# A change to a kernel

A Trainium2 kernel in Tile. Each change is traced through the code before it is run; then its result is given, and at the end why.

## The inputs

From the reference program:

~~~python
D_MODEL = 2048
BATCH = 1
SEQ = 512
DEPTH = 1
RMS_EPS = 1e-6
PLE_DIM = 256
SSD_HEAD_DIM = 64
SSD_INNER = D_MODEL
SSD_HEADS = SSD_INNER // SSD_HEAD_DIM
SSD_GROUPS = 4
SSD_STATE = 128
SSD_BC = SSD_GROUPS * SSD_STATE
SSD_CHUNK = 256
CONV_K = 4
CONV_CH = SSD_INNER + 2 * SSD_BC
POOL_WINDOWS = (2, 4, 8, 16)
POOL_WIDTH = D_MODEL
POOL_GROUPS = len(POOL_WINDOWS)
POOL_GROUP_W = POOL_WIDTH // POOL_GROUPS
ATTN_PATTERNS = ((128, 1), (512, 4), (2048, 16))
ATTN_HEAD_DIM = 128
ATTN_HEADS_PER_GROUP = 4
ATTN_HEADS = ATTN_HEADS_PER_GROUP * len(ATTN_PATTERNS)
ATTN_QKV_W = ATTN_HEADS * ATTN_HEAD_DIM
ATTN_OUT = ATTN_HEADS_PER_GROUP * ATTN_HEAD_DIM
ATTN_BLOCK = 128
N_BRANCHES = 3
IN_SIZES = (SSD_INNER, CONV_CH, SSD_HEADS,
            POOL_WIDTH, POOL_WIDTH,
            ATTN_QKV_W, ATTN_QKV_W, ATTN_QKV_W,
            ATTN_OUT,
            N_BRANCHES * D_MODEL)
N_IN = sum(IN_SIZES)
IN_SPLITS = tuple(int(s) for s in np.cumsum(IN_SIZES)[:-1])
~~~

The reference program's inputs, by name, type and shape:

~~~text
x: float32 [1, 512, 2048]
p: float32 [1, 1, 512, 256]
norm_g: float32 [1, 2048]
w_in: float32 [1, 2048, 20512]
conv_w: float32 [1, 4, 3072]
conv_b: float32 [1, 3072]
dt_bias: float32 [1, 32]
a_log: float32 [1, 32]
d_skip: float32 [1, 32]
ssd_norm_g: float32 [1, 2048]
w_br_ssd: float32 [1, 2048, 2048]
pool_w: float32 [1, 4, 512, 512]
pool_scale: float32 [1, 2048]
w_br_pool: float32 [1, 2048, 2048]
q_norm_g: float32 [1, 128]
k_norm_g: float32 [1, 128]
w_br_attn: float32 [1, 512, 2048]
w_out: float32 [1, 2048, 2048]
ple_norm_g: float32 [1, 2048]
w_ple_gate: float32 [1, 2048, 2048]
w_ple_proj: float32 [1, 256, 2048]
~~~

## The kernel

This version passes the check below. Parts that the changes do not touch are left out, as marked.

~~~python
from collections import deque
from contextlib import ExitStack
import concourse.bass as bass
import concourse.tile as tile
from concourse import mybir
from concourse.masks import make_identity
from concourse._compat import with_exitstack
F32 = mybir.dt.float32
F32R = mybir.dt.float32r
AF = mybir.ActivationFunctionType
ALU = mybir.AluOpType
AX = mybir.AxisListType
PSUM = bass.MemoryType.PSUM
DRAM = bass.MemoryType.DRAM
L = 512
D = 2048
NT = 52
EPS = 1e-6
NEG = -3e38
SCALE = 128.0 ** -0.5
Z_SSD, XBC, BM, CM, DT = 0, 2048, 4096, 4608, 5120
U_POOL, Z_POOL, QO, KO, VO, Z_ATT, GATES = 5152, 7200, 9248, 10784, 12320, 13856, 14368
# ... lines 23 to 25 left out
def hybrid_kernel(ctx: ExitStack, tc: tile.TileContext, x, p, norm_g, w_in, conv_w, conv_b, dt_bias, a_log,
# ... lines 27 to 29 left out
    V, A, G, PE = nc.vector, nc.scalar, nc.gpsimd, nc.tensor
    x, out = x[0], out[0]
    p, w_in, conv_w = p[0, 0], w_in[0], conv_w[0]
    w_br_ssd, pool_w, w_br_pool, w_br_attn = w_br_ssd[0], pool_w[0], w_br_pool[0], w_br_attn[0]
    w_out, w_ple_gate, w_ple_proj = w_out[0], w_ple_gate[0], w_ple_proj[0]
    const = ctx.enter_context(tc.tile_pool(name="const", bufs=1))
    big = ctx.enter_context(tc.tile_pool(name="big", bufs=2))
    wp = ctx.enter_context(tc.tile_pool(name="wp", bufs=3))
    psum = ctx.enter_context(tc.tile_pool(name="psum", bufs=3, space=PSUM))
    dram = ctx.enter_context(tc.tile_pool(name="dram", bufs=1, space=DRAM))
    held = {"stack": ctx.enter_context(ExitStack())}
    held["tp"] = held["stack"].enter_context(tc.tile_pool(name="tp", bufs=NT))
    def swap(name, as_=None):
        held["stack"].close()
        held["stack"] = ctx.enter_context(ExitStack())
        if name == "tp":
            held["tp"] = held["stack"].enter_context(tc.tile_pool(name="tq", bufs=NT))
        else:
            held["sp"] = held["stack"].enter_context(tc.tile_pool(name="sp", bufs=1))
    ctx.enter_context(tc.manual_schedule())
    def T(name="t", dtype=F32):
        return held["tp"].tile([128, L], dtype, name=name, tag="t")
    def PS():
        return psum.tile([128, L], F32, name="ps", tag="s", bufs=2)
    def PG():
# ... lines 55 to 61 stand in the diff
            try:
                next(q[0])
                return
            except StopIteration:
                q.popleft()
    def tick():
# ... lines 68 to 75 stand in the diff
            yield
    plan, raws, parts = [], {}, {}
    state = {"dma": 0, "split": 0}
    EARLY = 6
    def load(n):
        while state["dma"] <= n and state["dma"] < len(plan):
            if callable(plan[state["dma"]]):
                if "sp" not in held:
                    return
                plan[state["dma"]]("load")
            else:
                src, k, c = plan[state["dma"]]
                t = wp.tile([128, k, c], F32, name="raw", tag="raw", bufs=3)
                nc.sync.dma_start(out=t, in_=src.rearrange("(k p) c -> p k c", p=128))
                raws[state["dma"]] = t
            state["dma"] += 1
    def split(n):
        while state["split"] <= n and state["split"] < len(plan):
            i = state["split"]
            if callable(plan[i]) and "sp" not in held:
# ... lines 96 to 101 stand in the diff
                _, k, c = plan[i]
            if c == 32:
                hl = wp.tile([128, k, 2 * c], F32R, name="hi", tag="hi")
                A.copy(hl[:, :, 0:c], r)
                V.tensor_sub(hl[:, :, c:], r, hl[:, :, 0:c].bitcast(F32))
                parts[i] = hl
            else:
# ... lines 109 to 114 stand in the diff
                plan[i]("done")
            state["split"] += 1
            load(i + 3)
    jobs = []
    def product(ps, lh, ll, rh, rl, first, last):
        PE.matmul(ps, lhsT=lh, rhs=rh, start=first, stop=False)
        PE.matmul(ps, lhsT=lh, rhs=rl, start=False, stop=False)
        PE.matmul(ps, lhsT=ll, rhs=rh, start=False, stop=last)
    def job_a(w, c0, kn, xk, evac, pre=None, post=None):
        es = []
        for e in range(kn // 2):
            plan.append((w[e * 256:(e + 1) * 256, c0:c0 + L], 2, L))
            es.append(len(plan) - 1)
        def run():
            ps = {}
            for e, idx in enumerate(es):
                split(idx + (1 if idx < 4 else 2))
                hi, lo = parts.pop(idx)
                for t in range(4):
                    if e == 0:
                        ps[t] = PG()
                    for k in range(2):
                        kt = 2 * e + k
                        xh, xl = xk(kt, t)
                        product(ps[t], xh, xl, hi[:, k], lo[:, k], kt == 0, kt == kn - 1)
                if e == len(es) - 1:
                    for t in range(4):
                        evac(t, ps[t])
                    if post:
                        post()
                tick()
        jobs.append((pre, run))
    def job_b(w, c0, kn, xk, evac, pre=None, post=None, tiles=2):
        es = []
        for e in range(kn // 4):
            plan.append((w[e * 512:(e + 1) * 512, c0:c0 + tiles * 128], 4, tiles * 128))
            es.append(len(plan) - 1)
        def run():
            ps = {}
            for e, idx in enumerate(es):
                split(idx + 2)
                hi, lo = parts.pop(idx)
                for n in range(tiles):
                    if e == 0:
                        ps[n] = PG()
                    for k in range(4):
                        kt = 4 * e + k
                        xh, xl = xk(kt)
                        product(ps[n], hi[:, k, rows(n)], lo[:, k, rows(n)], xh, xl, kt == 0, kt == kn - 1)
                if e == len(es) - 1:
                    for n in range(tiles):
                        evac(n, ps[n])
                    if post:
                        post()
                tick()
        jobs.append((pre, run))
    def hook(f):
        jobs.append((f, lambda: None))
# ... lines 173 to 180 left out
    def make_left():
        sp = held["sp"]
        for n in ("S1", "S2", "S3", "S4"):
            SC[n] = tuple(sp.tile([128, 8, 256], F32R, name=n + "hl"[i], tag=n + "hl"[i]) for i in range(2))
        def part(i, name):
            return HT[i][:, 8 * (name[2] == "2") + q0:8 * (name[2] == "2") + q0 + 4,
                         256 * (name[1] == "2"):256 * (name[1] == "2") + 256].bitcast(F32)
        for q0 in (0, 4):
# ... lines 189 to 205 stand in the diff
            r = e * 256 + (1024 if n in "cd" else 0)
            c = c0 + (L if n in "bd" else 0)
            return w_in[r:r + 256, c:c + L].rearrange("(k p) c -> p k c", p=128)
        def fetch(n, e, small):
            if small:
                t = held["sp"].tile([128, 2, L], F32, name="rs", tag="rs", bufs=2)
            else:
                t = wp.tile([128, 2, L], F32, name="raw", tag="raw", bufs=3)
# ... lines 214 to 246 stand in the diff
        passes.append([(entry("a", e, (("a", False),)), entry("T2", e, (("b", True), ("d", False))),
                        entry("T3", e, ())) for e in range(4)])
# ... lines 249 to 277 stand in the diff
        def run():
            for es, names in zip(passes, lefts):
                for e in range(4):
                    for idx, name in zip(es[e], names):
                        split(idx + 2)
                        hi, lo = parts.pop(idx)
                        if e == 0:
                            ps[name] = ps.pop("L11") if name == "L12" else [PG(), PG()]
                        for t in range(2):
                            for k in range(2):
                                kt = 2 * e + k
                                xh, xl = left(name, kt, t)
                                first, last = e == 0 and k == 0 and name != "L12", e == 3 and k == 1
# ... lines 291 to 297 left out
    ident = const.tile([128, 128], F32, name="ident")
    make_identity(nc, ident)
    cols = const.tile([128, 188], F32, name="cols")
    SG, PSC, PLG, CB, QK, CW, DSK = 0, 16, 32, 48, 72, 76, 172
# ... lines 302 to 308 left out
    ss16, rt16 = sm(16), sm(16)
    ss16b, rt16b = sm(16), sm(16)
    scr16, scr16b = sm(16), sm(16)
    def rsqrt(dst, src, tmp, inv_n):
        V.tensor_scalar(src, src, inv_n, EPS, op0=ALU.mult, op1=ALU.add)
# ... lines 314 to 319 left out
    def split_to(hi, lo, src):
        A.copy(hi, src)
        V.tensor_sub(lo, src, hi.bitcast(F32))
    def split_scaled(hi, lo, ps, col):
        A.activation(hi, ps, AF.Identity, scale=col)
        V.scalar_tensor_tensor(lo, ps, col, hi.bitcast(F32), op0=ALU.mult, op1=ALU.subtract)
# ... lines 326 to 341 left out
    def load_columns():
        va, vb = T("va"), T("vb")
        V.memset(va[0:80, 0:128], 0.0)
        for o, ap, n in ((SG, ssd_norm_g, 16), (PSC, pool_scale, 16), (PLG, ple_norm_g, 16), (CB, conv_b, 24),
                         (QK, q_norm_g, 1), (QK + 1, k_norm_g, 1)):
            G.dma_start(out=va[o:o + n, 0:128], in_=ap[0].rearrange("(r c) -> r c", c=128))
        G.dma_start(out=vb[0:96, 0:128], in_=conv_w.rearrange("k (r c) -> (k r) c", c=128))
# ... lines 349 to 356 stand in the diff
        V.tensor_copy(cols[:, 0:76], ps[:, 0:76])
        V.tensor_copy(cols[:, CW:CW + 96], ps[:, 128:224])
        V.tensor_mul(cols[:, QK + 2:QK + 3], cols[:, QK:QK + 1], cols[:, QK + 1:QK + 2])
    def col(o):
        return cols[:, o:o + 1]
# ... lines 362 to 368 stand in the diff
            PE.matmul(ps[:, 0:128], lhsT=ident, rhs=ident, start=True, stop=True)
    def start():
        grow = T("grow")
        nc.sync.dma_start(out=grow[0:4], in_=norm_g.rearrange("o (r c) -> (o r) c", c=L))
        pt = load_p()
        load(0)
# ... lines 375 to 385 left out
        for kt in range(2):
            ps = PS()
            for t in range(4):
                c = (t % 2) * 256 + kt * 128
                PE.transpose(ps[:, rows(t)], pt[t // 2][:, c:c + 128], ident)
            pT[kt] = T("ph", F32R), T("pl", F32R)
            split_to(*pT[kt], ps)
        split(0)
        g_rows(0)
        g_rows(1)
        for j in range(2, 4):
# ... lines 397 to 402 stand in the diff
            A.activation(sq, xt[t][j], AF.Square, accum_out=ss16[:, 4 * t + j:4 * t + j + 1])
    def x_scale(t):
        V.tensor_reduce(rt16b[:, t:t + 1], ss16[:, 4 * t:4 * t + 4], axis=AX.X, op=ALU.add)
        rsqrt(rt16[:, t:t + 1], rt16b[:, t:t + 1], scr16[:, t:t + 1], 1.0 / D)
        for j in range(4):
            if j >= 2:
                G.tensor_scalar(xt[t][j], xt[t][j], rt16[:, t:t + 1], 1.0, op0=ALU.mult, op1=ALU.mult)
# ... lines 410 to 437 left out
    def hk(kt):
        return HT[0][:, kt], HT[1][:, kt]
    def hkt(kt, t):
        return HT[0][:, kt, rows(t)], HT[1][:, kt, rows(t)]
    def ple_evac(j):
        def f(t, ps):
            o = T("ple")
            if t % 4:
                V.tensor_copy(o, ps)
            else:
                A.copy(o, ps)
            nc.sync.dma_start(out=ple_d[rows(t), j * L:(j + 1) * L], in_=o)
        return f
    hook(start)
    hook(lambda: (x_sq(0), split(1), x_scale(0), x_sq(1)))
    hook(lambda: tasks.append(x_norm()))
# ... lines 454 to 478 stand in the diff
        m = T("mask")
        masks["t"] = m
        G.memset(m, 0.0)
        G.affine_select(out=m[:, 0:128], in_=m[:, 0:128], compare_op=ALU.is_ge, fill=NEG, base=0,
                        pattern=[[1, 128]], channel_multiplier=-1)
        G.affine_select(out=m[:, 128:256], in_=m[:, 128:256], compare_op=ALU.is_ge, fill=NEG, base=0,
                        pattern=[[-1, 128]], channel_multiplier=1)
        G.affine_select(out=m[:, 256:384], in_=m[:, 256:384], compare_op=ALU.is_ge, fill=NEG, base=0,
                        pattern=[[-1, 128]], channel_multiplier=1)
        v = m[:, 384:388]
        V.tensor_reduce(v, ident.rearrange("q (a c) -> q c a", c=4), axis=AX.X, op=ALU.max)
# ... lines 490 to 503 stand in the diff
            qv = raw[t].rearrange("q (h d) -> q h d", h=4)
            V.tensor_mul(qv, qv, rt[:, 4 * t:4 * t + 4][:, :, None].to_broadcast([128, 4, 128]))
        yield
        yield
        r = DIL[gi]
        for h in range(4):
            ps = PS()
# ... lines 511 to 517 left out
            if is_k:
                A.activation(ov, iv, AF.Identity, scale=col(QK + 2))
            else:
                A.copy(ov, iv)
# ... lines 522 to 529 stand in the diff
            oo[gi, h] = T("o")
        for b in range(4):
            wide = gi == 0 and b > 0
            kw = 256 if wide else 128
            nh = L // kw
            k0 = (b - 1) * 128 if wide else b * 128
# ... lines 536 to 543 left out
            for z in range(4 // nh):
# ... lines 545 to 550 left out
                ev = e.rearrange("q (h k) -> q h k", h=nh)
# ... lines 552 to 581 left out
            for h in range(4):
                if gi == 0:
                    ov, iv = oo[gi, h][:, rows(b)], ps[:, rows(h)]
                else:
                    ov, iv = oo[gi, h].rearrange("q (i r) -> q r i", r=4)[:, b], ps[:, rows(h)]
                if h % 2:
                    V.tensor_copy(ov, iv)
# ... lines 589 to 596 stand in the diff
    st_more = const.tile([128, 64], F32, name="st_more")
# ... lines 598 to 635 stand in the diff
        for gi in range(3):
            r = DIL[gi]
            for s in range(2):
                ps = PS()
                for b in range(4):
                    PE.transpose(ps[0:4, rows(b)], stat[gi][s][:, 4 * b:4 * b + 4], ident)
                o = T("st")
# ... lines 643 to 652 left out
        for gi in range(3):
# ... lines 654 to 658 left out
        V.tensor_add(z[0:4], z[0:4], rw[1, 1][0:4])
        V.tensor_add(z[0:4], z[0:4], rw[2, 1][0:4])
        for i in range(4):
            V.reciprocal(z[0:4, rows(i)], z[0:4, rows(i)])
            yield
        for gi in range(3):
            V.tensor_mul(rw[gi, 0][0:4], rw[gi, 0][0:4], z[0:4])
# ... lines 666 to 696 stand in the diff
    def dt_prep():
        d0 = T("dt0")
        dts["bias"], dts["a"] = d0[:, 0:32], d0[:, 32:64]
        dts["d0"] = d0
        for o, ap in ((0, dt_bias), (32, a_log)):
            nc.sync.dma_start(out=d0[:, o:o + 32], in_=row_bcast(ap, 32))
        A.activation(dts["a"], dts["a"], AF.Exp)
        c = T("tri")
        dts["c"] = c
        G.memset(c, 1.0)
# ... lines 707 to 718 stand in the diff
        dec, etot, t1, t2 = (d2[:, rows(i)] for i in range(4))
        t3, t4 = d0[:, rows(1)], d0[:, rows(2)]
        dts.update(dt=dt, acum=acum, ea=ea, dec=dec, etot=etot)
        yield
        yield
        ps = PS()
        for c in range(4):
            PE.transpose(ps[:, c * 64:c * 64 + 64], o[0:64, rows(c)], ident[0:64, 0:64])
        cv = lambda a: a.rearrange("q (c h) -> q c h", c=4)
        bc = lambda a: a[:, None, :].to_broadcast([128, 4, 32])
        pv = ps[:, 0:256].rearrange("q (c s h) -> q c s h", c=4, s=2)
        V.tensor_tensor(cv(t1), pv[:, :, 0], bc(dts["bias"]), op=ALU.add)
        V.tensor_tensor(cv(t1), pv[:, :, 1], cv(t1), op=ALU.add)
        V.scalar_tensor_tensor(t2, t1, -1.0, t1, op0=ALU.mult, op1=ALU.max)
        A.activation(t2, t2, AF.Exp, scale=-1.0)
        yield
        V.tensor_scalar(t3, t2, 2.0, None, op0=ALU.add)
# ... lines 736 to 743 left out
        V.scalar_tensor_tensor(t4, t4, 1.0, t2, op0=ALU.add, op1=ALU.mult)
        V.tensor_scalar(t1, t1, 0.0, None, op0=ALU.max)
        V.scalar_tensor_tensor(dt, t4, 2.0, t1, op0=ALU.mult, op1=ALU.add)
# ... lines 747 to 749 left out
        ps = PS()
# ... lines 751 to 759 left out
        ps = PS()
        PE.transpose(ps[:, 0:128], acum, ident)
        PE.transpose(ps[:, 128:256], ea, ident)
        V.tensor_copy(t1, ps[:, 0:128])
        V.tensor_copy(t2, ps[:, 128:256])
# ... lines 765 to 772 stand in the diff
            for c in range(4):
                PE.transpose(ps[:, rows(c)], bt[:, rows(c)], ident)
            btok[j] = T("btok")
            A.copy(btok[j], ps)
            ps = PS()
            for c in range(4):
                PE.matmul(ps[:, rows(c)], lhsT=bt[:, rows(c)], rhs=ct[:, rows(c)], start=True, stop=True)
            cbm[j] = T("cbm")
            V.tensor_mul(cbm[j].rearrange("q (c l) -> q c l", c=4), ps.rearrange("q (c l) -> q c l", c=4),
                         dts["tri"][:, None, :].to_broadcast([128, 4, 128]))
            yield
# ... lines 784 to 800 left out
    def ssd_core(j, t0):
# ... lines 802 to 805 left out
        st = {}
# ... lines 807 to 829 left out
        for c in range(4):
# ... lines 831 to 863 left out
            for k in range(4):
                o = conv[4 * j + k][:, rows(c)]
                V.scalar_tensor_tensor(o, o, col(DSK + 4 * j + k), y[:, rows(k)], op0=ALU.mult, op1=ALU.add)
# ... lines 867 to 981 stand in the diff
        def u_evac(i):
            def f(n, ps):
                u[2 * i + n] = T("u")
                A.copy(u[2 * i + n], ps)
# ... lines 986 to 1004 left out
        def zp_evac(i):
            def f(n, ps):
                zp[2 * i + n] = T("zp")
                A.activation(zp[2 * i + n], ps, AF.Silu)
            return f
        def lin_evac(i):
            def f(n, ps):
# ... lines 1012 to 1038 stand in the diff
                MT[n] = big.tile([128, 16, L], F32R, name="m" + n, tag="H")
        yield
        for k in range(4):
            kt = 4 * j + k
            ps = PS()
            for t in range(4):
                PE.transpose(ps[:, rows(t)], m[t, j][:, rows(k)], ident)
            A.copy(MT["h"][:, kt], ps)
# ... lines 1047 to 1053 stand in the diff
        for t in range(4):
            xn[t, j] = T("xn")
            nc.sync.dma_start(out=xn[t, j], in_=x[rows(t), j * L:(j + 1) * L])
    def wo_evac(j):
        def f(t, ps):
            V.tensor_add(xn[t, j], xn[t, j], ps)
            sq = T("sq")
            A.activation(sq, xn[t, j], AF.Square, accum_out=ss16[:, 4 * t + j:4 * t + j + 1])
# ... lines 1062 to 1076 left out
    for j in range(4):
        job_a(w_out, j * L, 16, lambda kt, t: (MT["h"][:, kt, rows(t)], MT["l"][:, kt, rows(t)]), wo_evac(j),
              pre=lambda j=j: load_x(j), post=lambda j=j: tasks.append(xn_task(j)))
# ... lines 1080 to 1084 left out
    def gate_evac(j):
        def f(t, ps):
            last = j == 3 and t in (1, 3)
            n = 2 if j == 3 and t == 3 else 1
            w = L // n
            s = T("sg") if last else ps
            eng = G if j == 3 and t == 1 else V
            for i in range(n):
                c = slice(i * w, (i + 1) * w)
                A.activation(s[:, c], ps[:, c], AF.Sigmoid, scale=rt16[:, t:t + 1])
                eng.tensor_tensor(ple[t][:, c], s[:, c], ple[t][:, c], op=ALU.mult)
                eng.tensor_tensor(xn[t, j][:, c], xn[t, j][:, c], ple[t][:, c], op=ALU.add)
                (nc.sync if j == 3 else G).dma_start(out=out[rows(t), j * L + i * w:j * L + (i + 1) * w], in_=xn[t, j][:, c])
        return f
    for j in range(4):
        job_a(w_ple_gate, j * L, 16, lambda kt, t: (Xh[kt][:, rows(t)], Xl[kt][:, rows(t)]), gate_evac(j),
              pre=(lambda j=j: load_ple(j)))
    for pre, run in jobs:
# ... lines 1103 to 1109 stand in the diff
_OUTS = [((1, 512, 2048), 'float32')]
def kernel(**inputs):
    import numpy as _np
    import concourse.bacc as _bacc
    import concourse.tile as _tile
    from concourse import mybir as _mybir
    from concourse.bass_utils import run_bass_kernel_spmd as _run
    nc = _bacc.Bacc("TRN2", target_bir_lowering=False, num_devices=1)
    arrays, args = {}, []
    for name in _INS:
        a = _np.ascontiguousarray(inputs[name])
        arrays[f"in_{name}_dram"] = a
        args.append(nc.dram_tensor(f"in_{name}_dram", a.shape, _mybir.dt.from_np(a.dtype), kind="ExternalInput").ap())
    for i, (shape, dtype) in enumerate(_OUTS):
        dt = _mybir.dt.from_np(_np.dtype(dtype))
        args.append(nc.dram_tensor(f"out_{i}_dram", shape, dt, kind="ExternalOutput").ap())
# ... lines 1126 to 1130 left out
~~~

## The check

Each version is built for the chip and then run in the instruction-level simulator with its race detector on. The run must end, and the outputs must be finite and agree with the reference within bounds. A version can fail by a data race, a semaphore race, a deadlock, NaN or inf, wrong values, a read of memory that it has not written, or a refusal by the build. The simulator fills memory that was never written with NaN and refuses most reads of bytes that still belong to an earlier tile. Tile gives a tile its slot at its first write; tiles of one tag take their slots in the order in which the code first writes them, while other ready work may be reordered; a deadlock over slots is found when the kernel is built. The race detector takes semaphore waits and drains, with what follows from them, as order. Queue order serves between TensorE's matmuls and transposes, except in the row-tile case below; on another engine it does not order a compute instruction's write after an earlier compute instruction's read, whatever the distance. It also counts as data races, when nothing orders them, two engines on one PSUM bank and 32-partition quadrant, reads included; two matmuls from different row tiles of one tiling mode into one bank and quadrant; and two Pool instructions in which different Q7 cores both read or both write the same 16 partitions, the cores being counted from each operand's start partition. A wait on an engine's compute instruction covers its earlier compute instructions. Most reads of SBUF or PSUM bytes last written under another tensor's name are refused, padding included.

## Change 1, to the kernel above

~~~diff
--- before.py
+++ after.py
@@ -55,7 +55,7 @@
         return psum.tile([128, L], F32, name="pg", tag="g", bufs=6)
     def rows(t):
         return slice(t * 128, (t + 1) * 128)
-    tasks, other = deque(), deque()
+    tasks, other, third = deque(), deque(), deque()
     now = {"t": 0}
     def step(q):
         while q:
@@ -68,8 +68,12 @@
         now["t"] += 1
         step(tasks)
         step(other)
+        step(third)
     def flush():
-        while tasks or other:
+        while tasks:
+            tick()
+    def flush_all():
+        while tasks or other or third:
             tick()
     def fresh(t0, n):
         while now["t"] < t0 + n:
@@ -96,6 +100,7 @@
                 return
             load(i)
             if callable(plan[i]):
+                plan[i]("mix")
                 r, k, c = plan[i]("raw"), 2, L
             else:
                 r = raws.pop(i)
@@ -109,6 +114,8 @@
                 hi = wp.tile([128, k, c], F32R, name="hi", tag="hi")
                 lo = wp.tile([128, k, c], F32R, name="lo", tag="lo")
                 A.copy(hi, r)
+                if state["dma"] > i + 1 and callable(plan[i + 1]):
+                    plan[i + 1]("mix")
                 (G if 1 < i < EARLY else V).tensor_tensor(lo, r, hi.bitcast(F32), op=ALU.subtract)
                 parts[i] = (hi, lo)
             if callable(plan[i]):
@@ -189,17 +196,22 @@
             x = {}
             for n in ("L11", "L21", "L22", "L12"):
                 x[n] = sp.tile([128, 4, 256], F32, name="x4", tag="t2", bufs=4)
-                (G if n == "L12" else V).tensor_tensor(x[n], part(0, n), part(1, n), op=ALU.add)
+                V.tensor_tensor(x[n], part(0, n), part(1, n), op=ALU.add)
+                if n in ("L21", "L12"):
+                    yield
             x["S3"] = sp.tile([128, 4, 256], F32, name="x4", tag="rs", bufs=2)
             V.tensor_sub(x["S3"], x["L11"], x["L21"])
             V.tensor_add(x["L22"], x["L21"], x["L22"])
+            yield
             V.tensor_sub(x["L11"], x["L22"], x["L11"])
             V.tensor_sub(x["L12"], x["L12"], x["L11"])
+            yield
             for n, o in (("S2", "L11"), ("S3", "S3"), ("S4", "L12"), ("S1", "L22")):
                 h, l = (SC[n][i][:, q0:q0 + 4] for i in range(2))
                 A.copy(h, x[o])
                 V.tensor_sub(l, x[o], h.bitcast(F32))
-            yield
+                if n in ("S3", "S1"):
+                    yield
     def s_block(c0, evac):
         raw, ps, st = {}, {}, {}
         def src(n, e):
@@ -214,33 +226,26 @@
             nc.sync.dma_start(out=t, in_=src(n, e))
             raw[n, e] = t
         def entry(name, e, loads):
+            mixed = []
             def f(what):
                 if what == "load":
                     for n, small in loads:
                         fetch(n, e, small)
-                elif what == "raw":
+                elif what == "mix":
+                    if mixed:
+                        return
+                    mixed.append(1)
                     if name == "T2":
                         V.tensor_sub(raw["b", e], raw["d", e], raw["b", e])
                         t = held["sp"].tile([128, 2, L], F32, name="t2", tag="t2", bufs=4)
                         V.tensor_add(t, raw["b", e], raw["a", e])
-                        raw["T2", e], raw["T3", e] = t, raw.pop(("b", e))
-                        raw.pop(("a", e)), raw.pop(("d", e))
+                        raw["T2", e] = t
                     elif name == "T1":
                         V.tensor_sub(raw["d", e], raw["d", e], raw["T2", e])
-                        return raw["d", e]
                     elif name == "T4":
                         V.tensor_sub(raw["T2", e], raw["T2", e], raw["c", e])
-                        return raw["T2", e]
-                    return raw[name, e]
-                elif name in ("T3", "T1", "T4", "c"):
-                    raw.pop(({"T1": "d", "T4": "T2"}.get(name, name), e))
-                    if name == "T4":
-                        raw.pop(("c", e), None)
-            if name == "c":
-                keep = f
-                def f(what):
-                    if what != "done":
-                        return keep(what)
+                elif what == "raw":
+                    return raw[{"T3": "b", "T1": "d", "T4": "T2"}.get(name, name), e]
             plan.append(f)
             return len(plan) - 1
         passes = []
@@ -249,29 +254,27 @@
         passes.append([(entry("d", e, (("d", False),)), entry("T1", e, ())) for e in range(4)])
         passes.append([(entry("c", e, (("c", False),)), entry("T4", e, ())) for e in range(4)])
         lefts = (("L11", "S2", "S3"), ("S4", "S1"), ("L12", "L22"))
-        def tile_():
-            return held["sp"].tile([128, L], F32, name="st", tag="st", bufs=8)
         def after(name):
             for t in range(2):
                 p = ps[name][t]
                 if name == "L11":
-                    st["u2", t] = tile_()
+                    st["u2", t] = st_tile()
                     A.copy(st["u2", t], p)
                 elif name == "S2":
                     V.tensor_add(st["u2", t], st["u2", t], p)
                 elif name == "S3":
-                    st["u3", t] = tile_()
+                    st["u3", t] = st_tile()
                     V.tensor_add(st["u3", t], st["u2", t], p)
                 elif name == "S4":
                     V.tensor_add(st["u2", t], st["u2", t], p)
                 elif name == "S1":
-                    o = tile_()
+                    o = st_tile()
                     V.tensor_add(st["u2", t], st["u2", t], p)
                     V.tensor_add(o, st["u3", t], p)
                     evac(t, 1, st["u2", t], st["u2", t])
                     evac(2 + t, 1, o, o)
                 elif name == "L12":
-                    evac(t, 0, p, tile_())
+                    evac(t, 0, p, st_tile())
                 elif name == "L22":
                     V.tensor_sub(st["u3", t], st["u3", t], p)
                     evac(2 + t, 0, st["u3", t], st["u3", t])
@@ -349,8 +352,8 @@
         for i in range(2):
             G.dma_start(out=cols[64 * i:64 * i + 64, DSK:DSK + 16],
                         in_=bass.AP(tensor=d_skip.tensor, offset=d_skip.offset + i, ap=[[0, 64], [2, 16]]))
-        yield
-        yield
+        return va, vb
+    def turn_columns(va, vb):
         ps = PS()
         PE.transpose(ps[:, 0:76], va[0:76, 0:128], ident[0:76, 0:76])
         PE.transpose(ps[:, 128:224], vb[0:96, 0:128], ident[0:96, 0:96])
@@ -362,7 +365,7 @@
     Hh = big.tile([128, 16, L], F32R, name="hh", tag="H")
     Hl = big.tile([128, 16, L], F32R, name="hl", tag="H")
     HT = [Hh, Hl]
-    gb = []
+    gb, vab = [], []
     def warm(n):
         ps = PG()
         for _ in range(n):
@@ -397,6 +400,7 @@
             gb.append(T("gb"))
             G.dma_start(out=gb[j], in_=row_bcast(norm_g, L, j * L))
         load_xt(3)
+        vab.append(load_columns())
     def x_sq(t):
         for j in range(4):
             sq = T("sq")
@@ -454,25 +458,69 @@
     for j in range(4):
         job_a(w_ple_proj, j * L, 2, lambda kt, t: (pT[kt][0][:, rows(t)], pT[kt][1][:, rows(t)]), ple_evac(j))
     hook(flush)
+    hook(lambda: turn_columns(*vab.pop()))
     gate_d = dram.tile([3, L, D], F32, name="gate_d")
+    qkv_d = dram.tile([L, GATES - QO], F32, name="qkv_d")
+    bc_d = dram.tile([8, 128, L], F32, name="bc_d")
+    dt_d = dram.tile([64, L], F32, name="dt_d")
+    def st_tile():
+        return held["sp"].tile([128, L], F32, name="st", tag="st", bufs=8)
     def gate_evac(br, j):
         def f(t, half, src, o):
             A.activation(o, src, AF.Sigmoid)
             c = (j + half) * L
             nc.scalar.dma_start(out=gate_d[br, rows(t), c:c + L], in_=o)
         return f
+    def qkv_evac(c0):
+        def f(t, half, src, o):
+            if src is not o:
+                A.copy(o, src)
+            c = c0 - QO + half * L
+            nc.scalar.dma_start(out=qkv_d[rows(t), c:c + L], in_=o)
+        return f
     def enter():
         swap("sp")
-        load(state["split"])
-        split(state["split"])
         tasks.append(make_left())
-        step(tasks)
     hook(enter)
-    for br in (0, 2, 1):
+    dt_job_entry = len(plan)
+    plan.append((w_in[:, DT:DT + 32], 16, 32))
+    def dt_run():
+        split(dt_job_entry + 2)
+        hl = parts.pop(dt_job_entry)
+        ps = PG()
+        for kt in range(16):
+            xh, xl = hk(kt)
+            PE.matmul(ps[0:64], lhsT=hl[:, kt], rhs=xh, start=kt == 0, stop=False)
+            PE.matmul(ps[0:64], lhsT=hl[:, kt], rhs=xl, start=False, stop=kt == 15)
+        o = st_tile()
+        A.copy(o[0:64], ps[0:64])
+        nc.scalar.dma_start(out=dt_d[:, :], in_=o[0:64])
+        tick()
+    jobs.append((None, dt_run))
+    conv = {}
+    def conv_evac(ct0, get):
+        def f(n, ps):
+            ct = ct0 + n
+            a = get()
+            A.activation(a, ps, AF.Identity, bias=col(CB + ct), scale=col(CW + 72 + ct))
+            for s in range(1, 4):
+                V.scalar_tensor_tensor(a[:, s:], ps[:, :L - s], col(CW + (3 - s) * 24 + ct), a[:, s:],
+                                       op0=ALU.mult, op1=ALU.add)
+            A.activation(a, a, AF.Silu)
+            if ct >= 16:
+                nc.scalar.dma_start(out=bc_d[ct - 16], in_=a)
+            else:
+                conv[ct] = a
+        return f
+    for ct in range(16, 24, 2):
+        job_b(w_in, XBC + ct * 128, 16, hk, conv_evac(ct, st_tile))
+    hook(flush)
+    for b in range(5):
+        s_block(QO + 1024 * b, qkv_evac(QO + 1024 * b))
+    for br in (2, 0, 1):
         for j in (0, 2):
             s_block(GATES + br * D + j * L, gate_evac(br, j))
     hook(lambda: swap("tp"))
-    hook(lambda: tasks.append(load_columns()))
     qT, kT, vv, oo, stat = {}, {}, {}, {}, {}
     masks = {}
     def make_masks():
@@ -490,14 +538,48 @@
         V.tensor_scalar(v, v, -NEG, NEG, op0=ALU.mult, op1=ALU.add)
         mv = m[:, 256:384].rearrange("q (a c) -> q a c", c=4)
         V.tensor_tensor(mv, mv, v[:, None, :].to_broadcast([128, 32, 4]), op=ALU.min)
-    def qk_evac(raw, ss):
-        def f(t, ps):
-            q, sq = T("q"), T("sq")
-            A.copy(q, ps)
-            G.tensor_tensor(sq, q, q, op=ALU.mult)
+    def qkv_src(name, gi, t):
+        c = {"q": QO, "k": KO, "v": VO, "z": Z_ATT}[name] - QO + gi * L
+        if name == "v" and gi > 0:
+            return qkv_d.rearrange("(i r) c -> r i c", r=4)[t, :, c:c + L]
+        return qkv_d[rows(t), c:c + L]
+    def fetch_qkv(name, gi):
+        r = {}
+        for t in range(4):
+            r[t] = T(name)
+            nc.sync.dma_start(out=r[t], in_=qkv_src(name, gi, t))
+        return r
+    def qk_prep(name, gi, dst):
+        ss, rt, tmp = (ss16, rt16, scr16) if name == "q" else (ss16b, rt16b, scr16b)
+        raw = fetch_qkv(name, gi)
+        yield
+        yield
+        for t in range(4):
+            sq = T("sq")
+            G.tensor_tensor(sq, raw[t], raw[t], op=ALU.mult)
             V.tensor_reduce(ss[:, 4 * t:4 * t + 4], sq.rearrange("q (h d) -> q h d", h=4), axis=AX.X, op=ALU.add)
-            raw[t] = q
-        return f
+            if t % 2:
+                yield
+        yield from qk_norm(gi, raw, ss, rt, tmp, dst, name == "k")
+    at = {"begun": -1, "done": -1}
+    def prep_all():
+        for gi in range(3):
+            while at["begun"] < gi - 1:
+                yield
+            yield from qk_prep("q", gi, qT)
+            while at["done"] < gi - 1:
+                yield
+            yield from qk_prep("k", gi, kT)
+            at[gi] = True
+        yield from dt_task()
+        yield from ssd_prep()
+    def attn_all():
+        for gi in range(3):
+            while gi not in at:
+                yield
+            at["begun"] = gi
+            yield from attn_core(gi)
+            at["done"] = gi
     def qk_norm(gi, raw, ss, rt, tmp, dst, is_k):
         rsqrt(rt, ss, tmp, 1.0 / 128)
         for t in range(4):
@@ -522,8 +604,11 @@
             dst[gi, h] = o
             if h % 2 == 1:
                 yield
-    def attn_core(gi, t0):
-        yield from fresh(t0, 2)
+    def attn_core(gi):
+        for t, v in fetch_qkv("v", gi).items():
+            vv[gi, t] = v
+        yield
+        yield
         nm, den = stat[gi]
         r = DIL[gi]
         for h in range(4):
@@ -589,8 +674,9 @@
                 else:
                     A.copy(ov, iv)
             yield
-        if gi == 2:
-            other.append(combine())
+        for h in range(4):
+            G.dma_start(out=oo_d[gi, h], in_=oo[gi, h])
+    oo_d = dram.tile([3, 4, 128, L], F32, name="oo_d")
     sm_mx = sm(4)
     for gi in range(3):
         stat[gi] = (sm(16), sm(16)) if gi == 0 else None
@@ -598,38 +684,6 @@
     stat[1] = (st_more[:, 0:16], st_more[:, 16:32])
     stat[2] = (st_more[:, 32:48], st_more[:, 48:64])
     hook(make_masks)
-    def v_perm(gi):
-        def f(kt, t):
-            if gi == 0:
-                return hkt(kt, t)
-            return tuple(HT[i][:, kt].rearrange("q (i r) -> q r i", r=4)[:, t] for i in range(2))
-        return f
-    def v_evac(gi):
-        def f(t, ps):
-            v = T("v")
-            if t % 2:
-                V.tensor_copy(v, ps)
-            else:
-                A.copy(v, ps)
-            vv[gi, t] = v
-        return f
-    def attention(gi):
-        rq, rk = {}, {}
-        job_a(w_in, QO + gi * L, 16, hkt, qk_evac(rq, ss16),
-              post=lambda: tasks.append(qk_norm(gi, rq, ss16, rt16, scr16, qT, False)))
-        job_a(w_in, KO + gi * L, 16, hkt, qk_evac(rk, ss16b),
-              post=lambda: tasks.append(qk_norm(gi, rk, ss16b, rt16b, scr16b, kT, True)))
-        job_a(w_in, VO + gi * L, 16, v_perm(gi), v_evac(gi), post=lambda: tasks.append(attn_core(gi, now["t"])))
-    for gi in range(3):
-        attention(gi)
-    za_d = dram.tile([4, 128, L], F32, name="za_d")
-    ya_d = dram.tile([4, 128, L], F32, name="ya_d")
-    def za_evac(j):
-        def f(n, ps):
-            z = T("za")
-            A.activation(z, ps, AF.Silu)
-            nc.scalar.dma_start(out=za_d[2 * j + n], in_=z)
-        return f
     w_d = dram.tile([12, L], F32, name="w_d")
     def combine():
         rw = {}
@@ -666,31 +720,29 @@
             G.dma_start(out=w_d[4 * gi:4 * gi + 4, :], in_=rw[gi, 0][0:4])
         yield
         yield
+        za = fetch_qkv("z", 0)
         for h in range(4):
             for gi in range(3):
-                wb = T("wb")
+                wb, o = T("wb"), T("o")
                 nc.sync.dma_start(out=wb, in_=row_bcast(w_d, L, (4 * gi + h) * L))
-                rw[gi, h, "b"] = wb
+                nc.sync.dma_start(out=o, in_=oo_d[gi, h])
+                rw[gi, h, "b"], oo[gi, h] = wb, o
             yield
             for gi in range(3):
                 (V if gi == 0 else G).tensor_tensor(oo[gi, h], oo[gi, h], rw[gi, h, "b"], op=ALU.mult)
+            ps, z = PS(), T("za")
+            for t in range(4):
+                PE.transpose(ps[:, rows(t)], za[t][:, rows(h)], ident)
+            A.activation(z, ps, AF.Silu)
             yield
             o = oo[0, h]
             V.tensor_add(o, o, oo[1, h])
             V.tensor_add(o, o, oo[2, h])
-            G.dma_start(out=ya_d[h], in_=o)
-    conv = {}
-    def conv_evac(ct0):
-        def f(n, ps):
-            ct = ct0 + n
-            a = T("cv")
-            A.activation(a, ps, AF.Identity, bias=col(CB + ct), scale=col(CW + 72 + ct))
-            for s in range(1, 4):
-                V.scalar_tensor_tensor(a[:, s:], ps[:, :L - s], col(CW + (3 - s) * 24 + ct), a[:, s:],
-                                       op0=ALU.mult, op1=ALU.add)
-            A.activation(a, a, AF.Silu)
-            conv[ct] = a
-        return f
+            V.tensor_mul(o, o, z)
+            a, b = T("yah", F32R), T("yal", F32R)
+            split_to(a, b, o)
+            Yah[h] = (a, b)
+    Yah = {}
     dts = {}
     acT_d = dram.tile([128, 128], F32, name="acT_d")
     eaT_d = dram.tile([128, 128], F32, name="eaT_d")
@@ -707,12 +759,10 @@
         G.affine_select(out=c[:, 0:128], in_=c[:, 0:128], compare_op=ALU.is_ge, fill=0.0, base=0,
                         pattern=[[1, 128]], channel_multiplier=-1)
         dts["tri"], dts["one"] = c[:, 0:128], c[:, 128:256]
-    hook(dt_prep)
-    def dt_evac(ps):
+    def dt_task():
+        dt_prep()
         o = T("dtf")
-        A.copy(o[0:64], ps[0:64])
-        other.append(dt_task(o))
-    def dt_task(o):
+        nc.sync.dma_start(out=o[0:64], in_=dt_d[:, :])
         d1, d2 = T("dt1"), T("dt2")
         d0 = dts["d0"]
         dt, da, acum, ea = (d1[:, rows(i)] for i in range(4))
@@ -765,8 +815,13 @@
         G.dma_start(out=acT_d[:, :], in_=t1)
         G.dma_start(out=eaT_d[:, :], in_=t2)
     btok, cbm = {}, {}
-    def ssd_prep(t0):
-        yield from fresh(t0, 2)
+    def ssd_prep():
+        for j in range(4):
+            for i in (16 + j, 20 + j):
+                conv[i] = T("cv")
+                nc.sync.dma_start(out=conv[i], in_=bc_d[i - 16])
+        yield
+        yield
         for j in range(4):
             bt, ct = conv[16 + j], conv[20 + j]
             ps = PS()
@@ -867,115 +922,13 @@
             ssd_done[j] = c
             yield
     ssd_done = {}
-    dt_job_entry = len(plan)
-    plan.append((w_in[:, DT:DT + 32], 16, 32))
-    def dt_run():
-        split(dt_job_entry + 2)
-        hl = parts.pop(dt_job_entry)
-        ps = PG()
-        for kt in range(16):
-            xh, xl = hk(kt)
-            PE.matmul(ps[0:64], lhsT=hl[:, kt], rhs=xh, start=kt == 0, stop=False)
-            PE.matmul(ps[0:64], lhsT=hl[:, kt], rhs=xl, start=False, stop=kt == 15)
-        dt_evac(ps)
-        tick()
-    jobs.append((None, dt_run))
-    for ct in range(16, 24, 2):
-        job_b(w_in, XBC + ct * 128, 16, hk, conv_evac(ct),
-              post=(lambda: tasks.append(ssd_prep(now["t"]))) if ct == 22 else None)
-    for j in range(4):
-        for i in range(2):
-            ct = 4 * j + 2 * i
-            job_b(w_in, XBC + ct * 128, 16, hk, conv_evac(ct),
-                  post=(lambda j=j: tasks.append(ssd_core(j, now["t"]))) if i else None)
-    Y, Yh, Yl, sq_sum = conv, {}, {}, {}
-    def z_evac(kt0):
-        def f(n, ps):
-            kt = kt0 + n
-            assert ssd_done[kt // 4] == 3
-            z = T("zs")
-            A.activation(z, ps, AF.Silu)
-            y = Y[kt]
-            V.tensor_mul(y, y, z)
-            A.activation(z, y, AF.Square)
-            if kt == 0:
-                sq_sum["t"] = z
-            else:
-                G.tensor_tensor(sq_sum["t"], sq_sum["t"], z, op=ALU.add)
-        return f
-    for kt in range(0, 16, 2):
-        job_b(w_in, Z_SSD + kt * 128, 16, hk, z_evac(kt))
-    def y_norm():
-        yield
-        s, r, v = sq_sum["t"], T("r"), T("v")
-        ps = PS()
-        PE.matmul(ps, lhsT=dts["one"], rhs=s, start=True, stop=True)
-        V.tensor_scalar(v, ps, 1.0 / D, EPS, op0=ALU.mult, op1=ALU.add)
-        A.activation(s, v, AF.Sqrt)
-        for i in range(4):
-            V.reciprocal(r[:, rows(i)], s[:, rows(i)])
-        V.tensor_mul(s, r, r)
-        V.tensor_mul(s, s, v)
-        V.tensor_scalar(s, s, -0.5, 1.5, op0=ALU.mult, op1=ALU.add)
-        V.tensor_mul(r, r, s)
-        yield
-        for k0 in range(0, 16, 3):
-            ks = range(k0, min(k0 + 3, 16))
-            for kt in ks:
-                V.scalar_tensor_tensor(Y[kt], Y[kt], col(SG + kt), r, op0=ALU.mult, op1=ALU.mult)
-            for kt in ks:
-                Yh[kt], Yl[kt] = T("yh", F32R), T("yl", F32R)
-                A.copy(Yh[kt], Y[kt])
-                (V if kt % 3 == 0 else G).tensor_tensor(Yl[kt], Y[kt], Yh[kt].bitcast(F32), op=ALU.subtract)
-            yield
-    hook(lambda: tasks.append(y_norm()))
-    for j in range(2):
-        job_b(w_in, Z_ATT + j * 256, 16, hk, za_evac(j))
-    m, gs, MT = {}, {}, {}
-    def load_gates(br, j):
-        for t in range(4):
-            gs[t, j] = T("g")
-            nc.sync.dma_start(out=gs[t, j], in_=gate_d[br, rows(t), j * L:(j + 1) * L])
-    def merge(br, w, kn, xk, first, pre=None, after=None):
-        def ev(j):
-            def f(t, ps):
-                g = gs.pop((t, j))
-                V.tensor_mul(g, g, ps)
-                if first:
-                    m[t, j] = g
-                else:
-                    G.tensor_tensor(m[t, j], m[t, j], g, op=ALU.add)
-            return f
-        for j in range(4):
-            job_a(w, j * L, kn, lambda kt, t: tuple(a[:, rows(t)] for a in xk(kt)), ev(j),
-                  pre=lambda j=j: (pre() if pre and j == 0 else None, load_gates(br, j)),
-                  post=(lambda j=j: after(j)) if after else None)
-    merge(0, w_br_ssd, 16, lambda kt: (Yh[kt], Yl[kt]), True, pre=flush)
-    Yah = {}
-    def ya_split():
-        for h in range(4):
-            y, z = T("ya"), T("za")
-            nc.sync.dma_start(out=y, in_=ya_d[h])
-            nc.sync.dma_start(out=z, in_=za_d[h])
-            Yah[h] = (y, z)
-        yield
-        yield
-        for h in range(4):
-            y, z = Yah[h]
-            V.tensor_mul(y, y, z)
-            a, b = T("yah", F32R), T("yal", F32R)
-            split_to(a, b, y)
-            Yah[h] = (a, b)
-            yield
-    def merge_att():
-        merge(2, w_br_attn, 4, lambda kt: Yah[kt], False, pre=flush)
-    hook(lambda: tasks.append(ya_split()))
     inv = const.tile([128, 16], F32, name="inv")
     def make_inv():
         for t in range(16):
             G.memset(inv[:, t:t + 1], 1.0 / (t + 1))
     hook(make_inv)
-    Yp, Yph = {}, {}
+    Yph = {}
+    yp_d = dram.tile([16, 128, L], F32, name="yp_d")
     def pool_group(g):
         w = WINDOWS[g]
         u, zp, pl = {}, {}, {}
@@ -1012,27 +965,102 @@
                 k = 2 * i + n
                 kt = 4 * g + k
                 V.scalar_tensor_tensor(zp[k], ps, col(PSC + kt), zp[k], op0=ALU.mult, op1=ALU.mult)
-                Yp[kt] = zp[k]
+                G.dma_start(out=yp_d[kt], in_=zp[k])
             return f
         for i in range(2):
             job_b(w_in, U_POOL + g * L + i * 256, 16, hk, u_evac(i),
                   post=(lambda: tasks.append(pooled())) if i else None)
-        if g == 0:
-            merge_att()
         for i in range(2):
             job_b(w_in, Z_POOL + g * L + i * 256, 16, hk, zp_evac(i))
         for i in range(2):
             job_b(pool_w[g], i * 256, 4, lambda kt: pl[kt], lin_evac(i), pre=flush)
+    hook(lambda: (third.append(prep_all()), other.append(attn_all())))
     for g in range(4):
         pool_group(g)
-    def yp_split():
-        for kt in range(16):
-            a, b = T("yph", F32R), T("ypl", F32R)
-            split_to(a, b, Yp[kt])
-            Yph[kt] = (a, b)
-            if kt % 3 == 2:
+    hook(flush_all)
+    for j in range(4):
+        for i in range(2):
+            ct = 4 * j + 2 * i
+            job_b(w_in, XBC + ct * 128, 16, hk, conv_evac(ct, lambda: T("cv")),
+                  post=(lambda j=j: tasks.append(ssd_core(j, now["t"]))) if i else None)
+    Y, Yh, Yl, sq_sum = conv, {}, {}, {}
+    def z_evac(kt0):
+        def f(n, ps):
+            kt = kt0 + n
+            assert ssd_done[kt // 4] == 3
+            z = T("zs")
+            A.activation(z, ps, AF.Silu)
+            y = Y[kt]
+            V.tensor_mul(y, y, z)
+            A.activation(z, y, AF.Square)
+            if kt == 0:
+                sq_sum["t"] = z
+            else:
+                G.tensor_tensor(sq_sum["t"], sq_sum["t"], z, op=ALU.add)
+        return f
+    hook(lambda: other.append(combine()))
+    for kt in range(0, 16, 2):
+        job_b(w_in, Z_SSD + kt * 128, 16, hk, z_evac(kt))
+    def y_norm():
+        yield
+        s, r, v = sq_sum["t"], T("r"), T("v")
+        ps = PS()
+        PE.matmul(ps, lhsT=dts["one"], rhs=s, start=True, stop=True)
+        V.tensor_scalar(v, ps, 1.0 / D, EPS, op0=ALU.mult, op1=ALU.add)
+        A.activation(s, v, AF.Sqrt)
+        for i in range(4):
+            V.reciprocal(r[:, rows(i)], s[:, rows(i)])
+        V.tensor_mul(s, r, r)
+        V.tensor_mul(s, s, v)
+        V.tensor_scalar(s, s, -0.5, 1.5, op0=ALU.mult, op1=ALU.add)
+        V.tensor_mul(r, r, s)
+        yield
+        for k0 in range(0, 16, 2):
+            while k0 >= 6 and not at.get("merge0"):
                 yield
-    hook(lambda: tasks.append(yp_split()))
+            for kt in (k0, k0 + 1):
+                V.scalar_tensor_tensor(Y[kt], Y[kt], col(SG + kt), r, op0=ALU.mult, op1=ALU.mult)
+                Yh[kt], Yl[kt] = T("yh", F32R), T("yl", F32R)
+                A.copy(Yh[kt], Y[kt])
+                V.tensor_tensor(Yl[kt], Y[kt], Yh[kt].bitcast(F32), op=ALU.subtract)
+            yield
+    m, gs, MT = {}, {}, {}
+    def load_gates(br, j):
+        for t in range(4):
+            gs[t, j] = T("g")
+            nc.sync.dma_start(out=gs[t, j], in_=gate_d[br, rows(t), j * L:(j + 1) * L])
+    def merge(br, w, kn, xk, first, last=None, after=None):
+        def ev(j):
+            def f(t, ps):
+                g = gs.pop((t, j))
+                V.tensor_mul(g, g, ps)
+                if first:
+                    m[t, j] = g
+                else:
+                    G.tensor_tensor(m[t, j], m[t, j], g, op=ALU.add)
+            return f
+        for j in range(4):
+            job_a(w, j * L, kn, lambda kt, t: tuple(a[:, rows(t)] for a in xk(kt)), ev(j),
+                  pre=lambda j=j: (last() if last and j == 3 else None, load_gates(br, j)),
+                  post=(lambda j=j: after(j)) if after else None)
+    def yp_stream():
+        lo = {}
+        for kt in range(0, 18, 2):
+            yield
+            for k in (kt - 2, kt - 1):
+                if k >= 0:
+                    a = T("yph", F32R)
+                    A.copy(a, lo[k].bitcast(F32))
+                    V.tensor_sub(lo[k], lo[k].bitcast(F32), a.bitcast(F32))
+                    Yph[k] = (a, lo[k])
+            for k in (kt, kt + 1):
+                if k < 16:
+                    lo[k] = T("ypl", F32R)
+                    nc.sync.dma_start(out=lo[k].bitcast(F32), in_=yp_d[k])
+    hook(lambda: other.append(y_norm()))
+    merge(2, w_br_attn, 4, lambda kt: Yah[kt], True)
+    hook(lambda: (at.update(merge0=True), step(other)))
+    merge(0, w_br_ssd, 16, lambda kt: (Yh[kt], Yl[kt]), False, last=lambda: other.append(yp_stream()))
     def m_turn(j):
         if j == 0:
             for i, n in enumerate("hl"):
@@ -1047,7 +1075,7 @@
             V.tensor_sub(MT["l"][:, kt], ps, MT["h"][:, kt].bitcast(F32))
             if k % 2:
                 yield
-    merge(1, w_br_pool, 16, lambda kt: Yph[kt], False, pre=flush, after=lambda j: tasks.append(m_turn(j)))
+    merge(1, w_br_pool, 16, lambda kt: Yph[kt], False, after=lambda j: tasks.append(m_turn(j)))
     hook(lambda: [step(tasks) for _ in range(2)])
     xn, Xh, Xl = {}, {}, {}
     def load_x(j):
@@ -1103,7 +1131,7 @@
         if pre:
             pre()
         run()
-    flush()
+    flush_all()
 _INS = ['x', 'p', 'norm_g', 'w_in', 'conv_w', 'conv_b', 'dt_bias', 'a_log', 'd_skip', 'ssd_norm_g', 'w_br_ssd',
         'pool_w', 'pool_scale', 'w_br_pool', 'q_norm_g', 'k_norm_g', 'w_br_attn', 'w_out', 'ple_norm_g',
         'w_ple_gate', 'w_ple_proj']
~~~

### Trace

1. Hunks in order.
 - Queues: `third` added. `flush` now drains only `tasks`; `flush_all` drains all three.
 - `split`: own `"mix"`, then the next entry's `"mix"` placed between `A.copy(hi, r)` and the `lo` subtract.
 - `make_left`: all adds on V, more yields.
 - `s_block` entries: mixing is separated from `"raw"`, and pops are gone. `tile_` becomes `st_tile` (tag "st", 8 bufs).
 - `load_columns` returns `va, vb`; `turn_columns` does the transposes.
 - dt and B/C conv jobs move into the sp phase. q/k/v/z come from `s_block` through `qkv_d`; `bc_d`, `dt_d`, `oo_d` and `yp_d` are new DRAM tiles.
 - Attention, dt and ssd prep run as generators beside the pool groups.
 - Tail order is now x conv, z, merge 2, merge 0, merge 1. `y_norm` goes in pairs with a gate; `yp_stream` reloads Yp. All of these use tag "t", NT = 52 slots.

2. Columns. `load_columns` has no yield left, so `vab.append(load_columns())` holds two tiles. `va` is zeroed on rows 0..79 and loaded on rows 0..73; the transpose reads 0..75. `vb` is loaded on 96 rows and 96 are read. `turn_columns` runs before `enter` swaps the pool. The first printed reader that moved, `conv_evac` with `col(CB + ct)`, comes afterwards. This closes.

3. Plan indices. The four ple jobs give 0..3, dt is 4, the B/C jobs are 5..20, and the first `s_block` starts at 21. Does the "rs" fetch for entry 22 come before `make_left` has made its own "rs" tiles? `load(22)` is reached when i = 19 is split, from idx 17, the first trip of the fourth B/C job. Ticks before it: 1 + 12 = 13. `make_left` yields 6 times per `q0`, 12 in all, so 13 steps complete it. Its x4 tiles precede the fetch, and this closes.

4. sp space: eight [128,8,256] tiles at 8 KiB = 64, "t2" 16, "rs" 8, "st" 16; total 104 KiB, equal to 52 × 2 KiB for "tp". No growth.

5. `"mix"` order. Is `r` still intact when `lo` is taken?
 - Entry a, next T2: writes `raw["b"]` and a new tile; `a` is only read. Intact.
 - Entry T2, next T3: nothing is written.
 - Entry d, next T1: `r = plan[i]("raw")` is `raw["d", e]`. `load(i + 3)` after the previous entry makes `state["dma"]` at least i + 3, so the condition holds. T1's mix runs `V.tensor_sub(raw["d", e], raw["d", e], raw["T2", e])`, in place on `r`. Then `lo` = (d − T2) − hi(d).
 - Entry c, next T4: writes `raw["T2"]`, and `c` is only read.
 So in the d pass hi + lo is about d − T2, not d. `xh` is multiplied with both `hi` and `lo`, so the S4 product becomes about S4·(d − T2). `u2`, and with it one half of every s_block, is finite and wrong. Every dependency is ordered by Tile, so this is no race. It is a values fault seen only once the kernel runs.

6. DRAM hand-offs. `qkv_d` is 14368 − 9248 = 5120 wide; five blocks of 1024 cover it. Group columns for q, k, v and z stay inside. For gi > 0, v is read by rows `(i r)` with r = 4, which replaces the old strided lhsT. `bc_d` is indexed 0..7 for ct 16..23, and `dt_d` is written on all 64 rows. All writers precede the readers in code order. This closes.

7. `yp_stream`. `lo[k]` is F32R, loaded through an F32 bitcast; `A.copy(a, …)` makes hi and V overwrites lo with the remainder. `lo[k]` and its F32 bitcast are SBUF operands under the same tile name. This closes.

8. Tail slots, tag "t". Merge 2 is `first`, so `m[t, j] = g`: 4 × 4 = 16 tiles, read again by merge 0 and merge 1. During merge 2: 16 m, 8 Yah, and with three pairs done 12 Yh/Yl + 10 Y, plus `r`: 47. It fits.

9. Merge 0, j = 0. `at.update(merge0=True), step(other)` frees the gate; then `load_gates(0, 0)` writes 4 g tiles. Yah is dead. Is there room for the remaining pairs?
 - After k0 = 12: 16 m + 4 g + 28 Yh/Yl + Y14, Y15 + `r` = 51.
 - k0 = 14: Yh14 is the 52nd; Yl14 needs a 53rd while Y14 is its source.
 Could reordering free one? Not under `tc.manual_schedule()`, which keeps V's written order, with Yl14 before the scaling of Y15; but suppose that scaling ran early and freed `r`. Then Yl14 takes that slot, Y14 is freed, and Yh15 takes its place. The set is now 16 + 4 + 31 + Y15 = 52, and Yl15 needs another while it reads Y15.

10. What could release a slot there? The g tiles end at `G.tensor_tensor(m[t, j], m[t, j], g, …)`, in `evac`, which runs on `ps` after `kt == kn - 1`, i.e. kt = 15, whose `xk(15)` is `(Yh[15], Yl[15])`. So g waits for Yl15 and Yl15 waits for a slot. Yh and Yl 0..14 are read again for j = 1..3. The m tiles stay for merge 1. Y15 waits for Yl15 itself. A slower `y_norm` does not help: the first column job needs all 32 halves before its first evacuation, with the 4 gates first written earlier. 16 + 4 + 32 + 1 = 53 against 52.

11. Could fewer tiles be live? `T` always uses tag "t", and `swap("tp")` makes the pool with `bufs=NT`. Yl15 is a separate tile from Y15, since `V.tensor_tensor(Yl[kt], Y[kt], …)` is not in place. Nothing printed shortens the set.

12. The pool-phase peak, with attention beside u, zp and pl, cannot be summed because lines 536 to 581 and others are left out.

13. Two faults stand. The T1 mix spoils `lo` of d on every schedule, but shows only in a run. The 53rd tile in merge 0 is also certain, and a slot cycle is found while the kernel is built, so it is met first. The forecast is a deadlock over "t" slots at the last pair of `y_norm`; wrong values from step 5 would follow if that count were met.

Verdict before the run: it deadlocks (chance of passing: 3 in 100).

### Result

The version deadlocked.

~~~text
DeadlockException: Deadlock detected!
Tile yl_14479 (needed by I-14481, InstTensorTensor from kernel.py::1025) is waiting for a slot of tag 't' of pool 'tq' (bufs=52); all of that tag's slots are held by cv_12297, cv_12303, g_13957, g_13959, g_13961, g_13963, g_14047, g_14049, g_14051, g_14053, g_14143, g_14145, g_14147, g_14149, g_14229, g_14231, g_14233, g_14235, g_14315, g_14317, g_14319, g_14321, r_14033, yh_14090, yh_14095, yh_14134, yh_14139, yh_14186, yh_14191, yh_14306, yh_14311, yh_14358, yh_14363, yh_14398, yh_14403, yh_14438, yh_14443, yh_14478, yl_14091, yl_14096, yl_14135, yl_14140, yl_14187, yl_14192, yl_14307, yl_14 [cut]
Tile raw_14491 (needed by I-14492, InstDMACopy from kernel.py::93) is waiting for a slot of tag 'raw' (without tag= or offset=, a tile's tag is its name) of pool 'wp' (bufs=3); all of that tag's slots are held by raw_14371, raw_14411, raw_14451.
If the tiles on a line above must be live at the same time, raise bufs= for their tag or give some of them another tag.
  line 1154, in kernel: with _tile.TileContext(nc) as tc:
~~~

## Trying a fix

Steps 9 and 10 found it: `yl_14479` is Yl14, starved by 20 `g` tiles, two `cv`, `r`, 15 `yh`, and likely 14 `yl` (list cut). `load_gates(0, 0)` must follow the last pair. Step 5's early T1 mix must follow `lo`.

~~~diff
--- before.py
+++ after.py
@@ -115,7 +115,7 @@
                 lo = wp.tile([128, k, c], F32R, name="lo", tag="lo")
                 A.copy(hi, r)
+                (G if 1 < i < EARLY else V).tensor_tensor(lo, r, hi.bitcast(F32), op=ALU.subtract)
                 if state["dma"] > i + 1 and callable(plan[i + 1]):
                     plan[i + 1]("mix")
-                (G if 1 < i < EARLY else V).tensor_tensor(lo, r, hi.bitcast(F32), op=ALU.subtract)
                 parts[i] = (hi, lo)
             if callable(plan[i]):
@@ -1025,4 +1025,5 @@
                 V.tensor_tensor(Yl[kt], Y[kt], Yh[kt].bitcast(F32), op=ALU.subtract)
             yield
+        load_gates(0, 0)
     m, gs, MT = {}, {}, {}
     def load_gates(br, j):
@@ -1042,5 +1043,5 @@
         for j in range(4):
             job_a(w, j * L, kn, lambda kt, t: tuple(a[:, rows(t)] for a in xk(kt)), ev(j),
-                  pre=lambda j=j: (last() if last and j == 3 else None, load_gates(br, j)),
+                  pre=lambda j=j: (last() if last and j == 3 else None, load_gates(br, j) if br or j else None),
                   post=(lambda j=j: after(j)) if after else None)
     def yp_stream():
~~~

The last pair now peaks at 16 m + 32 halves + Y15 = 49; the four gates then make 52 once Y15 is released, and are written at the tick after e = 4, before the evacuation at e = 7. Merge 1 with its gates and 32 Yph halves also needs exactly 52. With the mix after `lo`, hi + lo is d again. Zero spare slots and values never yet compared remain the risk. Chance of passing: 77 in 100.

The patched version passed the check.

The build passes, and the outputs agree in the simulator; it was not run on a chip. The gate move cures the slot cycle; it gives up fetching the first four gates at the start of merge 0. Both faults were patched together, so neither hunk is proven alone. The cause's two "must follow" are too strong: fewer kept sums would also break the slot cycle, and a separate T1 tile, if there is room for it, would also keep `d` intact for `lo`.

## Why change 1 failed

A tile may be written ahead only if its slot can be spared until its reader runs. Gates are read only after the last operand pair, so they may not take slots which that pair needs. Before the change, merge 0 came first, with `m` still empty, and `pre=flush` finished `y_norm` before `load_gates`.

On a chip. The build stops while the instructions are being ordered, so no program exists and nothing reaches a chip.

The trace in hindsight. Steps 9 and 10 decided it: the build stopped at Yl14, where step 9 first found no slot, and step 10's count showed that reordering could not help. `r_14033` was still held, so step 9's best case did not arise.

Step 5 is false in "one half of every s_block": S4 goes only into `u2`, which leaves through `evac(t, 1, ...)` for t = 0 and 1, two of eight tiles, a quarter; `u3` is taken before S4. Its fault in `lo` of d stands in the code, but no run showed its wrong values; the patched version mixes after `lo`.

Step 12 rested on left-out lines; the passing run shows that the pool phase fits in its slots.

To carry over. When a change of order makes more tiles of one tag live together, count them at each first write, including the source of the tile being written and the tiles loaded ahead. If none of them can be released before that write, and the count with the new tile exceeds `bufs`, the build deadlocks.
